# A change to a kernel

A Trainium2 kernel in raw Bass. Each change is traced through the code before it is run; then its result is given, and at the end why.

## The inputs

From the reference program:

~~~python
D_MODEL = 1024
BATCH = 1
SEQ = 256
DEPTH = 2
ROPE_THETA = 10000.0
NORM_EPS = 1e-6
NEG_INF = -1e30
TINY = 1e-30
D_FF = 2816
Q_BLOCK = 128
MLA_HEADS = 8
MLA_NOPE = 64
MLA_ROPE = 32
MLA_V = 64
MLA_Q_LORA = 256
MLA_KV_LORA = 128
GLA_HEADS = 4
GLA_DK = 64
GLA_DV = 128
GLA_GATE_RANK = 16
GLA_GATE_TAU = 16.0
GLA_CHUNK = 64
NSA_HEADS = 16
NSA_KV_GROUPS = 4
NSA_HEAD_DIM = 64
NSA_CMP_LEN = 32
NSA_CMP_STRIDE = 16
NSA_CMP_HIDDEN = 128
NSA_SEL_LEN = 64
NSA_TOP_N = 16
NSA_WINDOW = 512
NSA_Q_BLOCK = 64
NSA_FORCE_SCORE = 1e4
HY_SPLITS = (MLA_Q_LORA, MLA_KV_LORA, MLA_ROPE, GLA_HEADS * GLA_DK, GLA_HEADS * GLA_DK,
             GLA_HEADS * GLA_DV, GLA_GATE_RANK, GLA_HEADS * GLA_DV)
HY_IN = sum(HY_SPLITS)
HY_OUT = MLA_HEADS * MLA_V + GLA_HEADS * GLA_DV
NSA_KV_WIDTH = NSA_KV_GROUPS * NSA_HEAD_DIM
NSA_SPLITS = (NSA_HEADS * NSA_HEAD_DIM,) + (NSA_KV_WIDTH,) * 6 + (NSA_HEADS * 3,)
NSA_IN = sum(NSA_SPLITS)
NSA_OUT = NSA_HEADS * NSA_HEAD_DIM
H_NA = 4
def setup_inputs(seed=0):
    out = dict(first_inputs(seed))
    for name, value in second_inputs(seed + 1).items():
        if name != "x":
            out[name + "_2"] = value
    return out
def setup_inputs(seed=0):
    import zlib
    import numpy as np
    out = dict(_drawn_inputs(seed))
    spreads = {}
    factors = {'mla_q_norm': 8.0,
     'mla_kv_norm': 5.238,
     'gla_out_norm': 5.513,
     'nsa_pos_k': 8.0,
     'q_norm_g_2': 5.713,
     'k_norm_g_2': 5.696,
     'norm2_g_2': 3.517,
     'conv_b_2': 5.088,
     'rpb_2': 4.168}
    for name, (base, spread) in spreads.items():
        noise = np.random.default_rng([zlib.crc32(name.encode()), seed]).standard_normal(out[name].shape)
        drawn = base * np.exp(spread * noise) if base else spread * noise
        out[name] = jnp.asarray(drawn.astype(out[name].dtype))
    for name, factor in factors.items():
        out[name] = (out[name] * factor).astype(out[name].dtype)
    return out
~~~

## The kernel

This version passes the check below. Parts that the changes do not touch are left out, as marked.

~~~python
from contextlib import ExitStack
import numpy as np
import concourse.bass as bass
from concourse import mybir
F32 = mybir.dt.float32
F32R = mybir.dt.float32r
BF16 = mybir.dt.bfloat16
I32 = mybir.dt.int32
ALU = mybir.AluOpType
ACT = mybir.ActivationFunctionType
X_AXIS = mybir.AxisListType.X
P = 128
S = 256
NT = S // P
D = 1024
KD = D // P
D_FF = 2816
STEPS = D_FF // 256
EPS = 1e-6
NEG = -1e30
TINY = 1e-30
UNIT = 2048
S_BANKS = (0, 1, 6)
NRAW = 3
NSPLIT = 3
HY_W = dict(cq=256, ckv=128, kr=32, gq=256, gk=256, gv=512, ga=16, gr=512)
HY_ORDER = ("gq", "gk", "ckv", "kr", "ga", "cq", "gv", "gr")
HY_GQ, HY_GK, HY_CKV, HY_KR, HY_GA, HY_CQ, HY_GV, HY_GR = (sum(HY_W[m] for m in HY_ORDER[:i]) for i in range(8))
HY_IN = sum(HY_W.values())
MLA_H, MLA_NOPE, MLA_ROPE, MLA_QK = 8, 64, 32, 96
GLA_H, GLA_DV, GLA_C, GLA_R = 4, 128, 64, 16
NS_W = dict(q=1024, kc=256, vc=256, ks=256, vs=256, kw=256, vw=256, g=48)
NS_ORDER = ("kc", "vc", "q", "g", "ks", "kw", "vs", "vw")
NS_KC, NS_VC, NS_Q, NS_G, NS_KS, NS_KW, NS_VS, NS_VW = (sum(NS_W[m] for m in NS_ORDER[:i]) for i in range(8))
NS_IN = sum(NS_W.values())
NS_H, NS_GR = 16, 4
CMP_LEN, CMP_STRIDE = 32, 16
NCMP = (S - CMP_LEN) // CMP_STRIDE + 1
SEC_W = dict(qa=256, ka=256, va=256, qd=384, kd=384, vd=384, qc=384, kc=128, vc=128)
SEC_ORDER = ("qa", "ka", "qd", "kd", "qc", "kc", "va", "vd", "vc")
QA, KA, QD, KDL, QC, KC, VA, VD, VC = (sum(SEC_W[m] for m in SEC_ORDER[:i]) for i in range(9))
SEC_IN = sum(SEC_W.values())
SEC_KINDS = ((QA, 8, 0, 1), (QD, 12, 8, 4), (QC, 8, 20, 6))
GRID = 64
HY_BLOCKS = [256, 256, 176] + [256] * 5
NSA_BLOCKS = [256] * 6 + [48] + [256] * 4
GLA_KV_BANKS = (4, 5, 2)
G_BLOCK = 6
SEC_BLOCKS = [256] * 10
FFN_UNITS = 3 * STEPS
FFN_NORM = [0, 2, 3, 5, 7, 9]
N_PAR = 10
OUT_UNITS = 4
_at, U = 0, {}
# ... lines 55 to 58 left out
    U[_name] = _at
    _at += _n
N_UNITS = _at
TURN = {n: q for q, n in enumerate(["n0", "n1", "m0", "n2", "n3", "n4", "m1", "n5",
                                    "n6", "m2", "n7", "n8", "m3", "n9"])}
JOB0 = {"mla": 0, "nsa": 8, "sec0": 40, "sec1": 56}
FT_GROUPS = {"mla": 9, "nsa": 12, "sec0": 14, "sec1": 14}
# ... lines 66 to 72 left out
def out_tile(m, place):
    return (place + 4) % KD if m == 0 else place if m == 1 else KD - 1 - place
NORM_STAGE = ["ffn0", "hy_in", "ffn1", "ffn2", "nsa_in", "ffn3", "sec_in0", "ffn4", "sec_in1", "ffn5"]
def rms_turn(n):
    return n + (1 if n >= 6 else 0)
# ... lines 78 to 83 left out
N_CONST = _c
G_NORM, G_OUT, G_Q, G_KV, N_GAIN = 0, 80, 96, 98, 99
def shape_constants():
    c = np.zeros((P, N_CONST), np.float32)
    def put(name, a):
        lo, hi = C[name]
        c[:, lo:hi] = np.asarray(a, np.float32).reshape(P, hi - lo)
# ... lines 91 to 111 left out
    def inv(theta, d):
        e = -np.arange(d // 2, dtype=np.float32) * np.float32(2.0 / d)
        return np.power(np.float64(theta), e.astype(np.float64)).astype(np.float32)
    put("freq", np.broadcast_to(np.concatenate([inv(10000.0, 32), inv(10000.0, 64)]), (P, 48)))
    def tables(pos, theta, d):
        ang = (pos.astype(np.float32)[:, None] * inv(theta, d)[None]).astype(np.float64)
        return np.cos(ang), np.sin(ang)
# ... lines 119 to 124 left out
def build(nc, stream, consts, gains, conv, x, positions, pos_rows, cmp_w1, cmp_w2, final_gain, gla_gain,
          gla_a2, gla_ba, q_gain2, k_gain2, rpb2, out):
    ctx = ExitStack()
    with ctx:
        def sb(name, shape, dt=F32):
            return ctx.enter_context(nc.sbuf_tensor(name, shape, dt))
        def sem(name):
            return ctx.enter_context(nc.semaphore(name))
        bank = [ctx.enter_context(nc.psum_tensor(f"bank{i}", [P, 512], F32)) for i in range(8)]
# ... lines 134 to 136 left out
        X = sb("X", [P, NT, D])
# ... lines 138 to 141 left out
        QT = sb("QT", [P, 16 * S])
        KT = sb("KT", [P, 12 * S])
        O = sb("O", [P, NT, D])
# ... lines 145 to 173 left out
        def const(name):
            return cst[:, C[name][0]:C[name][1]]
# ... lines 176 to 219 left out
        def ffn_unit(f, kind, s):
            u0 = U[f"ffn{f}"]
            if kind == "d":
                return u0 + (FFN_UNITS - 1 if s == STEPS - 1 else 3 * s + 4)
            g = u0 if s == 0 else u0 + 3 * s - 1
            return g if kind == "g" else g + 1
        def ffn_steps(eng, f, triple):
            triple(f, 0, None)
            triple(f, 1, None)
            with eng.Fori(0, 4) as i:
                triple(f, 2, i)
                triple(f, 3, i)
            triple(f, 10, None)
        def on(n, per, i):
            return n if i is None else i * per + n
        def tap(l, n, s, j, i):
            c = on(2 * s + j, 4, i)
            return ccol[:, l, n, c:c + 1] if i is None else ccol[:, l, n, bass.ds(c, 1)]
# ... lines 238 to 245 left out
        def sec_job(h):
            if h < 4:
                return dict(q=h, k=h, d=64, causal=False, bias=lambda qt: na_bias[:, qt, h, :],
                            v=lambda kt: proj[:, kt, VA + h * 64:VA + h * 64 + 64])
            if h < 10:
                return dict(q=h, k=h, d=64, causal=False, bias=None, dil=True,
                            v=lambda kt: proj[:, kt, VD + (h - 4) * 64:VD + (h - 4) * 64 + 64])
            g = (h - 10) // 3
            return dict(q=h, k=10 + g, d=64, causal=False, bias=None,
                        v=lambda kt: proj[:, kt, VC + g * 64:VC + g * 64 + 64])
        heads["sec0"] = heads["sec1"] = [sec_job(2 * (7 - i // 2) + i % 2) for i in range(16)]
        JOBS_PER_PAIR = {"mla": 2, "nsa": 4, "sec0": 2, "sec1": 2}
        def pair_after(stage, i, lag):
            n = JOBS_PER_PAIR[stage]
            last = i - lag
            return last // n if last >= 0 and last % n == n - 1 else None
        def late_pairs(stage, lag):
            n, jobs = JOBS_PER_PAIR[stage], len(heads[stage])
            return [q for q in range(jobs // n) if (q + 1) * n - 1 + lag >= jobs]
# ... lines 265 to 267 left out
        def kind_of(place):
            return 0 if place < 3 else 1 if place < 6 else 2
# ... lines 270 to 288 left out
        def ft_bank(stage, g):
            return g % 4 if stage != "nsa" else 4 + g % 4 if g < 8 else 4 + g % 2
        def ft_before(stage, g):
            return max((q for q in range(g) if ft_bank(stage, q) == ft_bank(stage, g)), default=None)
        def ft_scale(stage, g):
            return 0.125 if stage == "nsa" and g < NS_H // 2 else 1.0
        def ncols(job, qt):
            return P if job["causal"] and qt == 0 else S
        def pt_blocks(job):
            return [(0, 0), (1, 0), (1, 1)] if job["causal"] else [(0, 0), (1, 0), (0, 1), (1, 1)]
        def p_of(par, qt, lo, hi):
            return prob[:, par * 512 + qt * 256 + lo:par * 512 + qt * 256 + hi]
        def pts_of(par, lo, hi):
            return prob[:, 1024 + par * 512 + lo:1024 + par * 512 + hi]
        def q_(i):
            return QT[:, i * 512:(i + 1) * 512]
# ... lines 305 to 309 left out
        def chunks(ap):
            return ap.rearrange("p (a c i) -> p a c i", a=2, c=4)
# ... lines 312 to 323 left out
        def rotate(eng, lnk, x1, x2, cos, sin, t1, t2):
            lnk(eng.tensor_tensor(t1, x1, sin, ALU.mult))
            lnk(eng.tensor_tensor(t2, x2, sin, ALU.mult))
            lnk(eng.tensor_tensor(x1, x1, cos, ALU.mult))
            lnk(eng.tensor_tensor(x2, x2, cos, ALU.mult))
            lnk(eng.tensor_tensor(x1, x1, t2, ALU.subtract))
            lnk(eng.tensor_tensor(x2, x2, t1, ALU.add))
        def rope_heads(eng, lnk, view, off, half, cos_t, sin_t, tmp):
            n = view.shape[1]
            x1 = view[:, :, off:off + half]
            x2 = view[:, :, off + half:off + 2 * half]
            cos = cos_t.unsqueeze(1).to_broadcast([P, n, half])
            sin = sin_t.unsqueeze(1).to_broadcast([P, n, half])
            t1 = tmp[:, 0:n * half].rearrange("p (h d) -> p h d", h=n)
            t2 = tmp[:, n * half:2 * n * half].rearrange("p (h d) -> p h d", h=n)
            rotate(eng, lnk, x1, x2, cos, sin, t1, t2)
        def head_rms(tile, n):
            _, heads_n, o, _ = SEC_KINDS[n]
            return tile[:, 0:56].rearrange("p (t h) -> p t h", t=NT)[:, :, o:o + heads_n]
        def sec_heads(eng, lnk, n, t, l, tmp):
            def head_view(c, m):
                return proj[:, t, c:c + m * 64].rearrange("p (h d) -> p h d", h=m)
# ... lines 346 to 363 left out
            def load(u, j):
                sp.dma_start(raw[:, j, :], stream[u]).then_inc(raw_in[j], 16)
# ... lines 366 to 382 left out
        def _(pe):
            def norm(n):
                for t in range(NT):
                    pe.wait_ge((xn0, xn1)[t], n + 1)
                    for k in range(KD):
                        at = ((k % 2) * 2 + t) * P
                        ins = pe.transpose(bank[4 + k // 2][:, at:at + P], xn[:, t, k * P:(k + 1) * P], ident)
                        if t == 1 and k % 2:
                            ins.then_inc(xt_ps, 1)
            def token_major(u, name, width, out_bank, first_turn):
                pe.wait_ge(lo_done, u + 1)
                sl = u % 3
                for t in range(NT):
                    dst = out_bank[:, t * 256:t * 256 + width]
                    for k in range(KD):
                        if first_turn is not None and t == 0:
                            pe.wait_ge(xtl, 8 * first_turn + k + 1)
                        tok = slice(t * P, (t + 1) * P)
# ... lines 401 to 405 left out
            def gates(u, dst):
                pe.wait_ge(lo_done, u + 1)
                sl = u % NSPLIT
                for k in range(KD):
                    cols = slice(k * 256, k * 256 + 48)
                    pe.matmul(dst, w_hi[:, sl, cols], xt_hi[:, k, :], start=(k == 0), stop=False)
                    pe.matmul(dst, w_hi[:, sl, cols], xt_lo[:, k, :], start=False, stop=False)
                    ins = pe.matmul(dst, w_lo[:, sl, cols], xt_hi[:, k, :], start=False, stop=(k == KD - 1))
                ins.then_inc(unit_used, 1)
            def project(stage, u0, blocks, turn, after=None):
                p0 = PROJ0[stage]
                for c, width in enumerate(blocks):
                    if c >= 4:
                        pe.wait_ge(pj_evac, p0 + c - 3)
                    if stage == "nsa" and c == G_BLOCK:
                        gates(u0 + c, bank[c % 4][0:48, 0:S])
                        continue
                    if stage == "nsa" and c == G_BLOCK + 4:
                        pe.wait_ge(c_gate, 1)
                    token_major(u0 + c, stage, width, bank[c % 4], turn if c == 0 else None)
                    if after:
                        after(c)
            def mix_out(m):
                u0 = U[f"mix{m}"]
                turn = TURN[f"m{m}"]
                for c in range(OUT_UNITS):
                    u = u0 + c
                    pe.wait_ge(lo_done, u + 1)
                    sl = u % 3
                    last = c == OUT_UNITS - 1
                    for j, t in ([(0, 0), (1, 0), (0, 1), (1, 1)] if last else [(0, 0), (0, 1), (1, 0), (1, 1)]):
                        k = 2 * c + j
                        pe.wait_ge(xtl, 8 * turn + k + 1)
                        tok = slice(t * P, (t + 1) * P)
                        for lhs, w, in ((xt_hi, w_hi), (xt_hi, w_lo), (xt_lo, w_hi)):
                            for half in range(2):
                                cols = slice(j * D + half * 512, j * D + half * 512 + 512)
                                ins = pe.matmul(bank[2 * t + half][:, :], lhs[:, k, tok], w[:, sl, cols],
                                                start=(k == 0 and lhs is xt_hi and w is w_hi),
                                                stop=(k == KD - 1 and lhs is xt_lo))
                        if last and (j, t) == (1, 0):
                            ins.then_inc(x_half, 1)
                    ins.then_inc(unit_used, 1)
            def ffn_gu(f, kind, s, i):
                u = ffn_unit(f, kind, s)
                sl = u % NSPLIT
                pe.wait_ge(lo_done, on(u + 1, 6, i))
                dst = bank[2 * (s % 2) + (0 if kind == "g" else 1)]
                turn = TURN[f"n{FFN_NORM[f]}"]
                for j in range(2):
                    for k in range(KD):
                        if s == 0 and kind == "g" and j == 0:
                            pe.wait_ge(xtl, 8 * turn + k + 1)
                        cols = slice(k * 256 + j * P, k * 256 + (j + 1) * P)
# ... lines 460 to 464 left out
            def ffn_down(f, s, i):
                u = ffn_unit(f, "d", s)
                sl = u % NSPLIT
                pe.wait_ge(lo_done, on(u + 1, 6, i))
                pe.wait_ge(hl_done, on(f * STEPS + s + 1, 2, i))
                last = s == STEPS - 1
                for j, t in ([(0, 0), (1, 0), (0, 1), (1, 1)] if last else [(0, 0), (0, 1), (1, 0), (1, 1)]):
                    tok = slice(j * S + t * P, j * S + (t + 1) * P)
                    for lhs, w in ((h_hi, w_hi), (h_hi, w_lo), (h_lo, w_hi)):
                        for half in range(2):
                            cols = slice(j * D + half * 512, j * D + half * 512 + 512)
                            ins = pe.matmul(bank[4 + 2 * t + half][:, :], lhs[:, s % 2, tok], w[:, sl, cols],
                                            start=(s == 0 and j == 0 and lhs is h_hi and w is w_hi),
                                            stop=(last and j == 1 and lhs is h_lo))
                    if last and (j, t) == (1, 0):
                        ins.then_inc(x_half, 1)
                ins.then_inc(unit_used, 1)
            def triple(f, s, i):
                if s >= 2:
                    pe.wait_ge(mul_done, on(f * STEPS + s - 1, 2, i))
                ffn_gu(f, "g", s, i)
                ffn_gu(f, "u", s, i)
                if s:
                    ffn_down(f, s - 1, i)
            def ffn(f):
                ffn_steps(pe, f, triple)
                ffn_down(f, STEPS - 1, None)
            def feature_major(stage, lo=0, hi=None):
                a0, d0 = FT_A0[stage], FT_D0[stage]
                for g, (srcs, rows, _) in list(enumerate(ft_groups(stage)))[lo:hi]:
                    for n, (_, _, o, _) in enumerate(SEC_KINDS):
                        if stage[:3] == "sec" and g == o // 2:
                            pe.wait_ge(ft_ready_p, 4 + 3 * int(stage[3]) + n)
                            if n == 2:
                                pe.wait_ge(ft_ready_d, 4 + int(stage[3]))
                    before = ft_before(stage, g)
                    if before is not None:
                        if before % 2 == 0:
                            pe.wait_ge(ft_a, a0 + before // 2 + 1)
# ... lines 504 to 509 left out
            def attention(stage):
                jobs, j0 = heads[stage], JOB0[stage]
                def scores(i):
                    if i >= len(jobs):
                        return
                    if i >= 3:
                        pe.wait_ge(exp_done, 2 * (j0 + i - 2))
                    if stage == "nsa" and i == 2:
                        pe.wait_ge(c_pe, 1)
                    job, dst = jobs[i], bank[S_BANKS[i % 3]]
                    if stage[:3] == "sec" and i == 12:
                        pe.wait_ge(na_ready, int(stage[3]) + 1)
                    for qt in range(NT):
                        n = ncols(job, qt)
                        plain = not job["causal"] and job["bias"] is None
                        ins = pe.matmul(dst[:, qt * S:qt * S + n], qT[0:job["d"], job["q"], qt * P:(qt + 1) * P],
                                        kT[0:job["d"], job["k"], 0:n], start=True, stop=plain)
                        if job["causal"]:
                            ins = pe.matmul(dst[:, qt * S + qt * P:qt * S + (qt + 1) * P], ident_b[:, :],
                                            causal_b[:, :], start=False, stop=True)
                        elif not plain:
                            ins = pe.matmul(dst[:, qt * S:qt * S + n], const("flip"), job["bias"](qt), start=False,
                                            stop=True)
                    ins.then_inc(s_done, 1)
                def turn_p(i):
                    pe.wait_ge(p_scaled, j0 + i + 1)
                    if i >= 2:
                        pe.wait_ge(pt_evac, j0 + i - 1)
                    for n, (qt, kt) in enumerate(pt_blocks(jobs[i])):
                        ins = pe.transpose(bank[2 + i % 2][:, n * P:(n + 1) * P], p_of(i % 2, qt, kt * P, (kt + 1) * P),
                                           ident)
                    ins.then_inc(t_done, 1)
                def values(i):
# ... lines 543 to 546 left out
                    pair, at = i // per, i % per
                    if at == 0 and pair >= 2:
                        if stage[:3] == "sec":
                            pe.wait_ge(o_copied, 8 * int(stage[3]) + pair - 1)
# ... lines 551 to 556 left out
                    if stage == "nsa":
                        first = False
                        if at % 2 == 0:
                            g, j = job["q"] // 4, job["q"] % 4
                            pe.matmul(dst, vcz[:, g, :], pct[:, j * S:(j + 1) * S], start=True, stop=False)
                    last = stage != "nsa" or at % 2 == 1
                    pe.matmul(dst, job["v"](0), pts_of(i % 2, 0, S), start=first, stop=False)
                    if job["causal"]:
                        ins = pe.matmul(dst[:, P:S], job["v"](1), pts_of(i % 2, S, S + P), start=False, stop=last)
                    else:
                        ins = pe.matmul(dst, job["v"](1), pts_of(i % 2, S, 2 * S), start=False, stop=last)
                    ins.then_inc(pv_done, 1)
                def square_sums(place):
                    l = int(stage[3])
                    pe.wait_ge(o_copied, 8 * l + place + 1)
                    kind = kind_of(place)
                    if place == 3:
                        pe.wait_ge(e_m, 3 * l + 1)
                    dst = bank[7 if kind < 2 else 6][:, 0:S]
                    pe.matmul(dst, const("ones"), o_sq[:, place % 2, :], start=place in (0, 3, 6),
                              stop=place in (2, 5, 7)).then_inc(o_sum, 1)
                scores(0)
                scores(1)
                for i in range(len(jobs)):
                    scores(i + 2)
                    turn_p(i)
                    values(i - 1)
                    if stage[:3] == "sec" and pair_after(stage, i, 4) is not None:
                        square_sums(pair_after(stage, i, 4))
                values(len(jobs) - 1)
# ... lines 587 to 591 left out
            def wait_ft(stage):
                pe.wait_ge(ft_a, FT_A0[stage] + (FT_GROUPS[stage] + 1) // 2)
                pe.wait_ge(ft_d, FT_D0[stage] + FT_GROUPS[stage] // 2)
# ... lines 595 to 807 left out
        def _(act):
            own = [0]
            def link(ins):
                own[0] += 1
                ins.then_inc(act_own, 1)
                act.wait_ge(act_own, own[0])
            def split(u, i=None):
                if u >= N_UNITS:
                    return
                sl = u % NSPLIT
                act.wait_ge(raw_in[sl], on(16 * (u // NRAW + 1), 32, i))
                if u >= NSPLIT:
                    act.wait_ge(unit_used, on(u - NSPLIT + 1, 6, i))
                act.activation(w_hi[:, sl, :], raw[:, sl, :], ACT.Copy).then_inc(hi_done, 1)
            def norm(n, between=None):
                r = rms_turn(n)
                for t in range(NT):
                    if n == 0:
                        act.wait_ge(x_in[t], 16)
                    else:
                        act.wait_ge(x_upd, 4 * r - 2 + 2 * t)
                    act.activation(xn[:, t, :], X[:, t, :], ACT.Square, accum_out=ss[:, t:t + 1]).then_inc(sq_done, 1)
                if between:
                    between()
                for k in range(KD):
                    act.wait_ge(xt_ps, 4 * n + k // 2 + 1)
                    g = G_NORM + 8 * n + k
                    act.activation(xt_hi[:, k, :], bank[4 + k // 2][:, (k % 2) * S:(k % 2 + 1) * S], ACT.Copy,
                                   scale=gcol[:, g:g + 1]).then_inc(xth, 1)
                if n:
                    split(U[NORM_STAGE[n]] + NSPLIT - 1)
            def project(stage, u0, blocks, after=None, before=None):
                for c, width in enumerate(blocks):
                    if before:
                        before(c)
                    split(u0 + c + NSPLIT)
                    act.wait_ge(unit_used, u0 + c + 1)
                    if stage == "nsa" and c == G_BLOCK:
                        act.activation(gate_t, bank[c % 4][0:48, 0:S], ACT.Copy).then_inc(pj_evac, 1)
                        continue
                    src = bank[c % 4][:, :].rearrange("p (t n) -> p t n", t=2)
                    at = sum(blocks[:c])
                    act.activation(proj[:, :, at:at + width], src[:, :, 0:width], ACT.Copy).then_inc(pj_evac, 1)
                    if after:
                        after(c)
            def sec_rms(l, c):
                for n, (col, m, _, last) in enumerate(SEC_KINDS):
                    if c == last:
                        act.wait_ge(pj_evac, PROJ0[f"sec{l}"] + c + 1)
                        if n:
                            act.wait_ge(e_ms, 3 * l + n)
                        for t in range(NT):
                            act.activation(work[:, t * m * 64:(t + 1) * m * 64], proj[:, t, col:col + m * 64],
                                           ACT.Square).then_inc(e_sq, 1)
                    if c == last + (1 if n < 2 else 0):
                        act.wait_ge(e_ms, 3 * l + n + 1)
                        act.activation(head_rms(rstd, n), head_rms(ms, n), ACT.Sqrt).then_inc(e_rt, 1)
            def mix_out(m):
                for c in range(OUT_UNITS - 1):
                    split(U[f"mix{m}"] + c + NSPLIT)
            def triple(f, s, i):
                par = s % 2
                split(ffn_unit(f, "g", s) + NSPLIT, i)
                last = s == STEPS - 1
                if not last:
                    split(ffn_unit(f, "u", s) + NSPLIT, i)
                act.wait_ge(unit_used, on(ffn_unit(f, "u", s) + 1, 6, i))
                if s >= 2:
                    act.wait_ge(mul_done, on(f * STEPS + s - 1, 2, i))
                if f < 4:
                    act.activation(act_g[:, par, :], bank[2 * par][:, :], ACT.Silu).then_inc(actg_done, 1)
                else:
                    l = f - 4
                    for j in range(2):
                        act.activation(conv_y[:, par, j * S:(j + 1) * S], bank[2 * par][:, j * S:(j + 1) * S],
                                       ACT.Identity, scale=tap(l, 1, s, j, i), bias=tap(l, 3, s, j, i)).then_inc(cv_mid, 1)
                    act.wait_ge(cv_done, on(l * STEPS + s + 1, 2, i))
                    act.activation(act_g[:, par, :], conv_y[:, par, :], ACT.Gelu).then_inc(actg_done, 1)
                act.wait_ge(mul_done, on(f * STEPS + s + 1, 2, i))
                act.activation(h_hi[:, par, :], h_f, ACT.Copy).then_inc(hh_done, 1)
                if last:
                    split(ffn_unit(f, "u", s) + NSPLIT)
                if s:
                    split(ffn_unit(f, "d", s - 1) + NSPLIT, i)
            def ffn(f):
                ffn_steps(act, f, triple)
            def feature_major(stage, lo=0, hi=None):
                g0 = FT_A0[stage] + FT_D0[stage]
                for g, (srcs, rows, dst) in list(enumerate(ft_groups(stage)))[lo:hi]:
                    if g % 2:
                        continue
                    act.wait_ge(ft_ps, g0 + g + 1)
                    if dst is None:
                        src = bank[ft_bank(stage, g)][64:96, 0:S]
                        for h in range(MLA_H):
                            ins = act.activation(kT[64:96, h, :], src, ACT.Copy)
                        ins.then_inc(ft_a, 1)
                    else:
                        src = bank[ft_bank(stage, g)][0:rows, :].rearrange("p (h s) -> p h s", h=2)
                        act.activation(dst[0], src, ACT.Copy, scale=ft_scale(stage, g)).then_inc(ft_a, 1)
            def attention(stage):
                jobs, j0 = heads[stage], JOB0[stage]
                def evac(i):
                    act.wait_ge(t_done, j0 + i + 1)
                    if i >= 2:
                        act.wait_ge(pv_done, j0 + i - 1)
                    n = P * len(pt_blocks(jobs[i]))
                    act.activation(pts_of(i % 2, 0, n), bank[2 + i % 2][:, 0:n], ACT.Copy).then_inc(pt_evac, 1)
# ... lines 916 to 978 left out
            def nsa_exp(c):
                if c == 9:
                    act.wait_ge(c_sc, 1)
                    act.activation(pc, sc, ACT.Exp).then_inc(c_e, 1)
# ... lines 983 to 1005 left out
            act.wait_ge(gain_in, 16)
            norm(0, lambda: split(0))
            for u in range(1, NSPLIT):
                split(u)
            ffn(0)
            act.wait_ge(par_in, 16 * N_PAR)
# ... lines 1012 to 1018 left out
            act.activation(gla_sr.rearrange("p (t n) -> p t n", t=2), proj[:, :, HY_GR:HY_GR + 512],
                           ACT.Silu).then_inc(g_sr, 1)
            split(U["uq"] + NSPLIT)
            act.wait_ge(unit_used, U["uq"] + 1)
            for t in range(NT):
                for c0, n, b in ((0, 512, 4), (512, 256, 5)):
                    act.activation(prob[:, t * 768 + c0:t * 768 + c0 + n], bank[b + 2 * t][:, 0:n], ACT.Copy,
                                   scale=float(MLA_QK) ** -0.5).then_inc(mla_q, 1)
            split(U["ukv"] + NSPLIT)
            act.wait_ge(unit_used, U["ukv"] + 1)
            act.wait_ge(mla_up, 1)
# ... lines 1030 to 1068 left out
        def _(dve):
            own = [0]
            def link(ins):
                own[0] += 1
                ins.then_inc(dve_own, 1)
                dve.wait_ge(dve_own, own[0])
            def split(u, i=None):
                if u >= N_UNITS:
                    return
                sl = u % NSPLIT
                dve.wait_ge(hi_done, on(u + 1, 6, i))
                dve.tensor_tensor(w_lo[:, sl, :], raw[:, sl, :], w_hi[:, sl, :].bitcast(F32),
                                  ALU.subtract).then_inc(lo_done, 1)
            def mean_squares(lo, n, scale):
                return dve.tensor_scalar(ms[:, lo:lo + n], ss[:, lo:lo + n], scale, EPS, ALU.mult, ALU.add)
            def mean(r, t):
                dve.wait_ge(sq_done, 2 * r + t + 1)
                mean_squares(t, 1, 1.0 / D).then_inc(ms_done, 1)
            def norm(n, between=None):
                r = rms_turn(n)
                if n in (0, 6):
                    mean(r, 0)
                dve.wait_ge(rstd_done, 2 * r + 1)
                dve.tensor_scalar(xn[:, 0, :], X[:, 0, :], rstd[:, 0:1], None, ALU.mult).then_inc(xn0, 1)
                mean(r, 1)
                dve.wait_ge(rstd_done, 2 * r + 2)
                dve.tensor_scalar(xn[:, 1, :], X[:, 1, :], rstd[:, 1:2], None, ALU.mult).then_inc(xn1, 1)
                if between:
                    between()
                q, g0 = TURN[f"n{n}"], G_NORM + 8 * n
                for k in range(KD):
                    dve.wait_ge(xth, 8 * q + 2 * (k // 2) + 2)
                    src = bank[4 + k // 2][:, (k % 2) * S:(k % 2 + 1) * S]
                    hi = xt_hi[:, k, :].bitcast(F32)
                    dve.scalar_tensor_tensor(xt_lo[:, k, :], src, gcol[:, g0 + k:g0 + k + 1], hi,
                                             ALU.mult, ALU.subtract).then_inc(xtl, 1)
                if n:
                    split(U[NORM_STAGE[n]] + NSPLIT - 1)
            def project(u0, blocks, after=None, before=None):
                for c in range(len(blocks)):
                    if before:
                        before(c)
                    split(u0 + c + NSPLIT)
                    if after:
                        after(c)
            def sec_rms(l, c):
                for n, (_, m, o, last) in enumerate(SEC_KINDS):
                    if c == last:
                        dve.wait_ge(e_sq, 6 * l + 2 * n + 2)
                        link(dve.tensor_reduce(head_rms(ss, n), work[:, 0:2 * m * 64].rearrange(
                            "p (t h d) -> p t h d", t=NT, d=64), X_AXIS, ALU.add))
                        dve.tensor_scalar(head_rms(ms, n), head_rms(ss, n), 1.0 / 64, EPS, ALU.mult,
                                          ALU.add).then_inc(e_ms, 1)
                    if c == last + (1 if n < 2 else 0):
                        dve.wait_ge(e_rt, 3 * l + n + 1)
                        r, q = head_rms(rstd, n), head_rms(ss, n)
                        link(dve.reciprocal(r, r))
                        link(dve.tensor_tensor(q, r, r, ALU.mult))
                        link(dve.tensor_tensor(q, q, head_rms(ms, n), ALU.mult))
                        link(dve.tensor_scalar(q, q, -0.5, 1.5, ALU.mult, ALU.add))
                        dve.tensor_tensor(r, r, q, ALU.mult).then_inc(e_rs, 1)
                        dve.wait_ge(e_rs, 3 * l + n + 1)
                if c == SEC_KINDS[2][3] + 1:
                    sec_heads(dve, link, 2, 0, l, QT[:, 2560:3072])
                    dve.sem_inc(ft_ready_d, 1)
            def update_x(scale, first_bank, turn, last_unit):
                for j in range(4):
                    t, half = j // 2, j % 2
                    if j == 0:
                        dve.wait_ge(x_half, turn + 1)
                    if j == 2:
                        if turn < 9:
                            mean(turn + (1 if turn < 6 else 2), 0)
                        dve.wait_ge(unit_used, last_unit + 1)
                    dst = X[:, t, half * 512:(half + 1) * 512]
                    dve.scalar_tensor_tensor(dst, bank[first_bank + j][:, :], scale, dst, ALU.mult, ALU.add).then_inc(x_upd, 1)
            def mix_out(m):
                u0 = U[f"mix{m}"]
                for c in range(OUT_UNITS - 1):
                    split(u0 + c + NSPLIT)
                update_x(1.0, 0, (1, 4, 6, 8)[m], u0 + OUT_UNITS - 1)
            def triple(f, s, i):
                par = s % 2
                split(ffn_unit(f, "g", s) + NSPLIT, i)
                last = s == STEPS - 1
                if not last:
                    split(ffn_unit(f, "u", s) + NSPLIT, i)
                if f >= 4:
                    l = f - 4
                    for j in range(2):
                        y, g = conv_y[:, par, j * S:(j + 1) * S], bank[2 * par][:, j * S:(j + 1) * S]
                        dve.wait_ge(cv_mid, on(2 * (l * STEPS + s) + 2, 4, i))
                        dve.scalar_tensor_tensor(y[:, 1:S], g[:, 0:S - 1], tap(l, 0, s, j, i), y[:, 1:S], ALU.mult,
                                                 ALU.add).then_inc(cv_left, 1)
                    for j in range(2):
                        y, g = conv_y[:, par, j * S:(j + 1) * S], bank[2 * par][:, j * S:(j + 1) * S]
                        dve.wait_ge(cv_left, on(2 * (l * STEPS + s) + j + 1, 4, i))
                        ins = dve.scalar_tensor_tensor(y[:, 0:S - 1], g[:, 1:S], tap(l, 2, s, j, i), y[:, 0:S - 1],
                                                       ALU.mult, ALU.add)
                    ins.then_inc(cv_done, 1)
                dve.wait_ge(actg_done, on(f * STEPS + s + 1, 2, i))
                dve.wait_ge(unit_used, on(ffn_unit(f, "u", s) + 1, 6, i))
                if f or s:
                    dve.wait_ge(hl_done, on(f * STEPS + s, 2, i))
                dve.tensor_tensor(h_f, act_g[:, par, :], bank[2 * par + 1][:, :], ALU.mult).then_inc(mul_done, 1)
                dve.wait_ge(hh_done, on(f * STEPS + s + 1, 2, i))
                dve.tensor_tensor(h_lo[:, par, :], h_f, h_hi[:, par, :].bitcast(F32), ALU.subtract).then_inc(hl_done, 1)
                if last:
                    split(ffn_unit(f, "u", s) + NSPLIT)
                if s:
                    split(ffn_unit(f, "d", s - 1) + NSPLIT, i)
            def ffn(f):
                ffn_steps(dve, f, triple)
                update_x(0.5 if f < 4 else 1.0, 4, (0, 2, 3, 5, 7, 9)[f], ffn_unit(f, "d", STEPS - 1))
            def feature_major(stage, lo=0, hi=None):
                g0 = FT_A0[stage] + FT_D0[stage]
                for g, (srcs, rows, dst) in list(enumerate(ft_groups(stage)))[lo:hi]:
                    if g % 2 == 0:
                        continue
                    dve.wait_ge(ft_ps, g0 + g + 1)
                    src = bank[ft_bank(stage, g)][0:rows, :].rearrange("p (h s) -> p h s", h=2)
                    dve.tensor_scalar(dst[0], src, ft_scale(stage, g), None, ALU.mult).then_inc(ft_d, 1)
            def attention(stage):
                jobs, j0 = heads[stage], JOB0[stage]
                def maxima(i):
                    if i >= len(jobs):
                        return
                    dve.wait_ge(s_done, j0 + i + 1)
                    b, job = bank[S_BANKS[i % 3]], jobs[i]
                    if "dil" in job:
                        link(dve.tensor_tensor(b[:, :], b[:, :], const("dil"), ALU.add))
# ... lines 1200 to 1207 left out
                def lo_part(pair):
                    if pair is None or stage[:3] == "sec":
                        return
                    place = pair + (4 if stage == "mla" else 0)
                    dve.wait_ge(xth, 8 * TURN["m0" if stage == "mla" else "m1"] + place + 1)
                    dve.tensor_tensor(xt_lo[:, place, :], bank[4 + pair % 2][:, 0:S], xt_hi[:, place, :].bitcast(F32),
                                      ALU.subtract).then_inc(xtl, 1)
# ... lines 1215 to 1231 left out
                for i in range(len(jobs)):
                    maxima(i + 2)
                    scale(i + 1)
                    lo_part(pair_after(stage, i, 2))
                    if stage[:3] == "sec" and i == 10:
                        kind_mean(int(stage[3]), 0)
                for pair in late_pairs(stage, 2):
                    lo_part(pair)
            def hybrid_step(c):
# ... lines 1241 to 1259 left out
                if c == 6:
# ... lines 1261 to 1266 left out
                    b4 = chunks(gla_b)
                    last = b4[:, :, :, 63:64].to_broadcast([P, 2, 4, 64])
                    dve.tensor_tensor(chunks(gla_d), b4, last, ALU.subtract).then_inc(g_d, 1)
                    dve.wait_ge(g_e, 3)
                    dve.tensor_tensor(gla_qi, gla_q, gla_ei, ALU.mult).then_inc(g_qk, 1)
# ... lines 1272 to 1285 left out
            def kind_mean(l, kind):
                dve.wait_ge(o_sum, 8 * l + (3, 6, 8)[kind])
                dst = o_rs[:, kind * S:(kind + 1) * S]
                link(dve.tensor_scalar(dst, bank[7 if kind < 2 else 6][:, 0:S], 1.0 / (384, 384, 256)[kind], EPS,
                                       ALU.mult, ALU.add))
                dve.reciprocal(dst, dst).then_inc(e_m, 1)
# ... lines 1292 to 1339 left out
            def nsa_rotate(c):
                b = c - 1 if c < 7 else c
                if b in (2, 3, 4, 5, 7, 8):
                    dve.wait_ge(pj_evac, PROJ0["nsa"] + b + 1)
                    at = sum(NSA_BLOCKS[:b])
                    rope_heads(dve, link, proj[:, 0, at:at + 256].rearrange("p (h d) -> p h d", h=4), 0, 32,
                               rcos[:, 0, 16:48], rsin[:, 0, 16:48], rope_t)
                    if b in (5, 8):
                        dve.sem_inc(ft_ready_d, 1)
            def compressed_scores():
                dve.wait_ge(c_s, 1)
                s4 = sc.rearrange("p (t h n) -> p t h n", t=2, n=32)
                add = const("cmp_add").rearrange("p (t n) -> p t n", t=2)
                for t in range(NT):
                    link(dve.tensor_tensor(s4[:, t], bank[6 + t][:, :].rearrange("p (h n) -> p h n", n=32),
                                           add[:, t, :].unsqueeze(1).to_broadcast([P, 16, 32]), ALU.add))
                link(dve.tensor_reduce(small[:, 1, :], sc.rearrange("p (h n) -> p h n", n=32), X_AXIS, ALU.max))
                s3 = sc.rearrange("p (h n) -> p h n", n=32)
                dve.tensor_tensor(s3, s3, small[:, 1, :].unsqueeze(2).to_broadcast([P, 32, 32]), ALU.subtract)\
                   .then_inc(c_sc, 1)
# ... lines 1360 to 1382 left out
            dve.tensor_copy(causal_b[:, :], const("causal")).then_inc(const_ready, 1)
            norm(0, lambda: split(0))
            for u in range(1, NSPLIT):
                split(u)
            dve.wait_ge(par_in, 16 * N_PAR)
            link(dve.tensor_scalar(head_gain[:, :, 0:3, :], head_gain[:, :, 0:3, :], 0.125, None, ALU.mult))
# ... lines 1389 to 1392 left out
            TWO_PI = 2 * np.pi
# ... lines 1394 to 1396 left out
            MAGIC = 1.5 * 2 ** 23
            def reduced(dst, shift):
                k = rsin[:, :, :]
                link(dve.tensor_scalar(k, ang[:, :, :], float(1 / TWO_PI), 0.25 * shift, ALU.mult, ALU.add))
                link(dve.tensor_scalar(k, k, MAGIC, MAGIC, ALU.add, ALU.subtract))
                link(dve.scalar_tensor_tensor(dst, k, -C1, ang[:, :, :], ALU.mult, ALU.add))
                link(dve.scalar_tensor_tensor(dst, k, -C2, dst, ALU.mult, ALU.add))
                link(dve.scalar_tensor_tensor(dst, k, -C3, dst, ALU.mult, ALU.add))
                if shift:
                    link(dve.tensor_scalar(dst, dst, float(np.pi / 2), None, ALU.add))
                link(dve.tensor_scalar(dst, dst, 3.1415925, -3.1415925, ALU.min, ALU.max))
# ... lines 1408 to 1444 left out
            dve.tensor_tensor(O[:, :, 512:1024], gla_qz.rearrange("p (t n) -> p t n", t=2),
                              gla_sr.rearrange("p (t n) -> p t n", t=2), ALU.mult).then_inc(mla_up, 1)
            split(U["uq"] + NSPLIT)
            dve.wait_ge(mla_q, 2)
            v = prob[:, 0:768].rearrange("p (h d) -> p h d", h=MLA_H)
            rope_heads(dve, link, v, MLA_NOPE, 16, rcos[:, 0, 0:16], rsin[:, 0, 0:16], QT[:, 2048:2560])
            dve.sem_inc(ft_ready_d, 1)
            split(U["ukv"] + NSPLIT)
            for k in range(4):
                dve.wait_ge(xth, 8 * TURN["m0"] + 2 * (k // 2) + 2)
# ... lines 1455 to 1483 left out
                def scale(place):
                    g = G_OUT + 8 * l + out_tile(2, place)
                    kind = kind_of(place)
                    dve.wait_ge(e_mr, 2 * l + (1 if kind < 2 else 2))
                    dve.scalar_tensor_tensor(o_t[:, place, :], o_t[:, place, :], gcol[:, g:g + 1],
                                             o_rs[:, kind * S:(kind + 1) * S], ALU.mult, ALU.mult).then_inc(o_scaled, 1)
# ... lines 1490 to 1502 left out
            def link(ins):
                own[0] += 1
                ins.then_inc(pool_own, 1)
                pool.wait_ge(pool_own, own[0])
            def inv_sqrt(lo, n):
                return pool.tensor_tensor(rstd[:, lo:lo + n], ms[:, lo:lo + n], neg_half[:, lo:lo + n], ALU.pow)
            def norm(r):
                for t in range(NT):
                    pool.wait_ge(ms_done, 2 * r + t + 1)
                    inv_sqrt(t, 1).then_inc(rstd_done, 1)
            def fetch_bias(l):
                for r2 in range(2):
                    for qt in range(NT):
                        for h in range(4):
                            at = rpb2[l, h, 7 - (2 * qt + r2), 15:16]
                            src = bass.AP(tensor=at.tensor, offset=at.offset - (GRID - 1), ap=[[1, 64], [31, 4], [1, 64]])
                            pool.dma_start(na_bias[64 * r2:64 * r2 + 64, qt, h, :], src).then_inc(b_in, 16)
            def mask_bias(l):
                pool.wait_ge(b_in, 256 * (l + 1))
                v = work[:, 2048:4096].rearrange("p (n c) -> p n c", c=64)
                m = const("na_mask").unsqueeze(1).to_broadcast([P, 32, 64])
                pool.tensor_tensor(v, v, m, ALU.add).then_inc(na_ready, 1)
# ... lines 1525 to 1573 left out
def _stream(a):
    s = np.zeros((N_UNITS, P, UNIT), np.float32)
    def columns(u, w, c0, n):
        k = w.shape[0] // P
        s[u].reshape(P, k, UNIT // k)[:, :, 0:n] = w[:, c0:c0 + n].reshape(k, P, n).transpose(1, 0, 2)
    def rows(u, w, r0):
        s[u].reshape(P, 2, D)[:] = w[r0:r0 + 2 * P].reshape(2, P, D).transpose(1, 0, 2)
    def ffn(f, gate, up, down):
        u0 = U[f"ffn{f}"]
        for t in range(STEPS):
            g = u0 + max(3 * t - 1, 0)
            columns(g, gate, 256 * t, 256)
            columns(g + 1, up, 256 * t, 256)
            rows(u0 + (FFN_UNITS - 1 if t == STEPS - 1 else 3 * t + 4), down, 256 * t)
    def project(u0, w, blocks):
        for c, n in enumerate(blocks):
            columns(u0 + c, w, sum(blocks[:c]), n)
    def reorder(w, widths, order):
        at = dict(zip(widths, np.cumsum([0] + list(widths.values()))))
        return w[:, np.concatenate([at[m] + np.arange(widths[m]) for m in order])]
# ... lines 1594 to 1603 left out
    for m, w in enumerate((a["hy_w_out"][0], a["nsa_w_out"][0], a["w_out_2"][0], a["w_out_2"][1])):
        w = np.concatenate([w[out_tile(m, k) * P:(out_tile(m, k) + 1) * P] for k in range(KD)])
        for c in range(OUT_UNITS):
            rows(U[f"mix{m}"] + c, w, 256 * c)
    return s
def _lay_out(a):
    def cols(v):
        return np.ascontiguousarray(v.reshape(-1, P).T)
# ... lines 1612 to 1628 left out
def kernel(**inputs):
# ... lines 1630 to 1633 left out
    for name, v in _lay_out({k: np.asarray(v) for k, v in inputs.items()}).items():
        v = np.ascontiguousarray(v)
        arrays[f"in_{name}"] = v
        args.append(nc.dram_tensor(f"in_{name}", v.shape, mybir.dt.from_np(v.dtype), kind="ExternalInput").ap())
    args.append(nc.dram_tensor("out_0", (1, S, D), F32, kind="ExternalOutput").ap())
# ... lines 1639 to 1642 left out
~~~

## The check

Each version is built for the chip and then run in the instruction-level simulator with its race detector on. The run must end, and the outputs must be finite and agree with the reference within bounds. A version can fail by a data race, a semaphore race, a deadlock, NaN or inf, wrong values, a read of memory that it has not written, or a refusal by the build. The simulator fills memory that was never written with NaN and refuses most reads of bytes that still belong to an earlier tile. The race detector takes semaphore waits and drains, with what follows from them, as order. Queue order serves between TensorE's matmuls and transposes, except in the row-tile case below; on another engine it does not order a compute instruction's write after an earlier compute instruction's read, whatever the distance. It also counts as data races, when nothing orders them, two engines on one PSUM bank and 32-partition quadrant, reads included; two matmuls from different row tiles of one tiling mode into one bank and quadrant; and two Pool instructions in which different Q7 cores both read or both write the same 16 partitions, the cores being counted from each operand's start partition. A wait on an engine's compute instruction covers its earlier compute instructions. Most reads of SBUF or PSUM bytes last written under another tensor's name are refused, padding included.

## Change 1, to the kernel above

~~~diff
--- before.py
+++ after.py
@@ -829,6 +829,8 @@
                     act.activation(xn[:, t, :], X[:, t, :], ACT.Square, accum_out=ss[:, t:t + 1]).then_inc(sq_done, 1)
                 if between:
                     between()
+                if n:
+                    split(U[NORM_STAGE[n]] + NSPLIT - 2)
                 for k in range(KD):
                     act.wait_ge(xt_ps, 4 * n + k // 2 + 1)
                     g = G_NORM + 8 * n + k
@@ -863,7 +865,7 @@
                         act.wait_ge(e_ms, 3 * l + n + 1)
                         act.activation(head_rms(rstd, n), head_rms(ms, n), ACT.Sqrt).then_inc(e_rt, 1)
             def mix_out(m):
-                for c in range(OUT_UNITS - 1):
+                for c in range(OUT_UNITS - 2):
                     split(U[f"mix{m}"] + c + NSPLIT)
             def triple(f, s, i):
                 par = s % 2
@@ -887,7 +889,7 @@
                 act.activation(h_hi[:, par, :], h_f, ACT.Copy).then_inc(hh_done, 1)
                 if last:
                     split(ffn_unit(f, "u", s) + NSPLIT)
-                if s:
+                if s and not last:
                     split(ffn_unit(f, "d", s - 1) + NSPLIT, i)
             def ffn(f):
                 ffn_steps(act, f, triple)
@@ -1144,7 +1146,7 @@
                     dve.scalar_tensor_tensor(dst, bank[first_bank + j][:, :], scale, dst, ALU.mult, ALU.add).then_inc(x_upd, 1)
             def mix_out(m):
                 u0 = U[f"mix{m}"]
-                for c in range(OUT_UNITS - 1):
+                for c in range(OUT_UNITS - 2):
                     split(u0 + c + NSPLIT)
                 update_x(1.0, 0, (1, 4, 6, 8)[m], u0 + OUT_UNITS - 1)
             def triple(f, s, i):
@@ -1175,7 +1177,7 @@
                 dve.tensor_tensor(h_lo[:, par, :], h_f, h_hi[:, par, :].bitcast(F32), ALU.subtract).then_inc(hl_done, 1)
                 if last:
                     split(ffn_unit(f, "u", s) + NSPLIT)
-                if s:
+                if s and not last:
                     split(ffn_unit(f, "d", s - 1) + NSPLIT, i)
             def ffn(f):
                 ffn_steps(dve, f, triple)
~~~

### Trace

1. The hunks in order:
 - ACT `norm`: for n>0 a new `split(U[NORM_STAGE[n]] + NSPLIT - 2)`, that is stage unit U+1, before the `xt_hi` loop. It touches `w_hi`, `raw`, `raw_in`, `unit_used`, `hi_done`.
 - ACT `mix_out`: loop of 3 becomes 2, so one split fewer.
 - ACT `triple`: the last step drops the d split.
 - DVE `mix_out`: loop of 3 becomes 2 (`w_lo`, `lo_done`).
 - DVE `triple`: the last step drops the d split.
 - DVE `norm` has no hunk.

2. Which unit moves on ACT? Take ffn0 with u0=0. At s=10, `ffn_unit` gives g=29, u=30, d(9)=31. The splits are 32, then 33 (hy_in+0), and formerly 34 (hy_in+1). ACT now does 34 in `norm(1)`, then 35 by `NSPLIT - 1`. The sequence 32, 33, 34, 35 stays complete. For the mixes, c=0,1 give +3,+4 (next stage unit 0), and the norm gives +1 and +2. ACT is consistent.

3. Is ACT's moved write safe? Split 34 waits `unit_used` for 32, so unit 31, the previous user of slot 1, is consumed. `norm(1)` comes after x_upd, later than that. This closes: `act.wait_ge(unit_used, on(u - NSPLIT + 1, 6, i))`.

4. Does DVE replace its removed split? The printed DVE `norm` runs `between`, the `xt_lo` loop, then only `split(U[NORM_STAGE[n]] + NSPLIT - 1)`, which is unit 35. No printed DVE line splits 34. Its low half is never formed: slot 34%3=1 of `w_lo` keeps unit 31's low part. `lo_done` falls one short.

5. Does the first shortfall stop PE? After ffn0, `lo_done` is 34. DVE `split(35)` waits `hi_done` 36, which ACT supplies, giving `lo_done` 35. PE at unit 34 waits for 35, so it passes and multiplies stale `w_lo`. Unit 35 waits for 36, met by split 36, whose ACT half needs `unit_used` 34; unit 33 gives that. So a lag of one is covered by the three-unit lookahead. The waits become later, so no unordered `w_lo` access appears: `w_hi` of 34 is covered because split 35 waited `hi_done` 36. The values are finite but wrong here. The SP reload waits and the middle of the hybrid stage are left out.

6. Does mix0's last unit pass with lag one? Call it m+3. PE wants `lo_done` m+4, so DVE must have split m+4. DVE `mix_out` at c=1 does exactly that, with ACT needing `unit_used` m+2. That is met by units m and m+1, so it passes.

7. `norm(2)` opens ffn1 at U. DVE again omits U+1 and does U+2, so the lag is two: `lo_done` is U+3-2 = U+1. Unit U passes. Unit U+1 needs U+2, from split U+3 in triple 0, which needs `unit_used` U+1; it passes. Unit U+2 needs split U+4, which needs `unit_used` U+2; it passes. A middle trip, s=2: g=U+5 needs split U+7 (end of triple 1), u=U+6 needs split U+8, d(1)=U+7 needs split U+9. In `unit_used` each requires only the preceding unit used, and all pass.

8. The end of ffn1, s=10: g=U+29, u=U+30, d(9)=U+31, d(10)=U+32. DVE splits U+32 first, then `split(ffn_unit(f, "u", s) + NSPLIT)`, U+33. The following d split is now skipped. Through U+33 the full count would be U+34; less two it is U+32. Unit U+31 needs U+32 and passes. `ffn_down(f, STEPS - 1, None)` for U+32 runs `pe.wait_ge(lo_done, on(u + 1, 6, i))`, needing U+33.

9. Can anything raise it? DVE next enters `update_x`, whose first line waits `x_half`, incremented by the matmuls of this same `ffn_down`, behind its wait. DVE's next split lies in `norm(3)`, beyond `update_x`. ACT's `norm(3)` waits `x_upd`, but no ACT instruction increments `lo_done` anyway. PE waits on DVE, and DVE waits on PE.

10. Other places: later norms would lengthen the lag further. The tail `if u >= N_UNITS` is unaffected. No new operand or allocation appears, so the build has nothing new to refuse.

11. Weighing: the stale `w_lo` yields finite wrong values on the way, but outputs are compared only if the run ends. The `lo_done` cycle at ffn1's last down unit is certain on every schedule, and it would come earlier only if a left-out wait is tighter. The forecast is a deadlock.

Verdict before the run: it deadlocks (chance of passing: 2 in 100).

### Result

The version deadlocked.

~~~text
DeadlockException: Deadlock detected!
simulate(): machine quiescent with 33 timeline(s) still parked — deadlock:
  core 0 I-10623: parked on SemWait { wait: SyncWait { sync_type: semaphore, id: 112, ant_name: Some("x_half"), wait_mode: sem_ge_imm, wait_value: Some(3), wait_reg: None }, receive_overhead_ns: 7 }
  core 0 I-12474: parked on SemWait { wait: SyncWait { sync_type: semaphore, id: 114, ant_name: Some("ms_done"), wait_mode: sem_ge_imm, wait_value: Some(7), wait_reg: None }, receive_overhead_ns: 35 }
[cut]
~~~

## Trying a fix

Steps 4, 8 and 9 found it: `x_half` 3 is `update_x` turn 2 after ffn1, and `ms_done` 7 is Pool awaiting `mean(3, 0)` behind it. The message is cut before PE's `lo_done`. DVE `norm` must supply the missing U+1 split, as ACT's does.

~~~diff
--- before.py
+++ after.py
@@ -1098,4 +1098,6 @@
                 if between:
                     between()
+                if n:
+                    split(U[NORM_STAGE[n]] + NSPLIT - 2)
                 q, g0 = TURN[f"n{n}"], G_NORM + 8 * n
                 for k in range(KD):
~~~

DVE again splits every unit once and in ACT's order: stage units U, U+1, U+2. Its new wait, `hi_done` U+2, needs only ACT's squares and `unit_used` U-1, both free of this DVE point, so no cycle forms. `w_lo` stays ordered through `hi_done`. `update_x` already orders X and the later norm. The remaining risk is a left-out SP load or wait that relied on the earlier split; that looks small. Chance of passing: 93 in 100.

The patched version passed the check.

The pass confirms that with the split in DVE's `norm` the counts close, left-out waits included, and the numbers agree; the patched version was not run on a chip. It cures the fault and gives up no part of the change; no printed line needs the same mend. The forecast's "needs only ACT's squares and `unit_used` U-1" is false: ACT's split of U+1 also waits on `raw_in[sl]`, which SP's load raises.

## Why change 1 failed

The rule comes from the code: a unit of the stream is split in two halves, `w_hi` on ACT and `w_lo` on DVE, and `lo_done` counts units only if DVE splits each one once, in order. Before the change, DVE's `mix_out` and last `triple` split stage unit U+1 ahead of `update_x`, in step with ACT, so `norm` had only U+2 left to do.

A chip would hang too: the Trainium skill's page on debugging hangs lists unsatisfiable semaphore waits as a cause. Not run on a chip.

The trace in hindsight. The forecast was right. Steps 4, 8 and 9 decided it, and they hold. Step 5 noted that the SP reload waits and the middle of the hybrid stage are left out; the failing run got as far as ffn1's end, so they stopped nothing earlier. The stale `w_lo` of steps 4 and 5 is a second fault, whose wrong numbers never came to a comparison. The patched version has neither, because DVE splits that unit again.

To carry over. When a step shared by two engines is moved, check that each engine that lost it at the old place gained it at the new one. Then carry the counter's deficit forward, because lookahead can hide a lag of one, and a lag of two can still pass until the increment that a wait needs comes only behind that wait.
